# A change to a kernel

A Trainium2 kernel in raw Bass. Each change is traced through the code before it is run; then its result is given, and at the end why.

## The inputs

From the reference program:

~~~python
D_MODEL = 1024
BATCH = 1
SEQ = 256
DEPTH = 2
DEC_BATCH = 8
DEC_SEQ = 1
PAST_LEN = 2048
PAGE_SIZE = 128
SSD_HEADS = 16
SSD_HEAD_DIM = 64
SSD_INNER = SSD_HEADS * SSD_HEAD_DIM
SSD_GROUPS = 2
SSD_STATE = 128
SSD_CONV_DIM = SSD_INNER + 2 * SSD_GROUPS * SSD_STATE
CONV_WIDTH = 4
CHUNK = 128
LRU_HEADS = 16
LRU_BLOCK = 64
LRU_WIDTH = LRU_HEADS * LRU_BLOCK
LRU_C = 8.0
MIX_WIDTH = SSD_INNER + LRU_WIDTH
IN_WIDTH = SSD_INNER + SSD_CONV_DIM + SSD_HEADS + 2 * LRU_WIDTH
D_FF = 2816
N_EXPERTS = 8
TOP_K = 2
D_FF_EXPERT = 3584
N_DENSE = (DEPTH + 1) // 2
N_MOE = DEPTH // 2
EPS = 1e-6
kernel_name = "hymba_ssd_rglru_moe_step"
~~~

The reference program's inputs, by name, type and shape:

~~~text
x_prompt: float32 [1, 256, 1024]
x_sample: float32 [8, 1, 1024]
state_ssd: float32 [2, 8, 16, 64, 128]
state_ssd_conv: float32 [2, 8, 3, 1536]
state_lru: float32 [2, 8, 1024]
state_lru_conv: float32 [2, 8, 3, 1024]
ln_mix: float32 [2, 1024]
w_in: float32 [2, 1024, 4624]
ssd_conv_w: float32 [2, 4, 1536]
ssd_conv_b: float32 [2, 1536]
ssd_dt_bias: float32 [2, 16]
ssd_A_log: float32 [2, 16]
ssd_D: float32 [2, 16]
ssd_norm: float32 [2, 1024]
lru_conv_w: float32 [2, 4, 1024]
lru_conv_b: float32 [2, 1024]
lru_w_a: float32 [2, 16, 64, 64]
lru_b_a: float32 [2, 1024]
lru_w_x: float32 [2, 16, 64, 64]
lru_b_x: float32 [2, 1024]
lru_lambda: float32 [2, 1024]
lru_norm: float32 [2, 1024]
w_out: float32 [2, 2048, 1024]
ln_ffn: float32 [2, 1024]
ffn_w_gate: float32 [1, 1024, 2816]
ffn_w_up: float32 [1, 1024, 2816]
ffn_w_down: float32 [1, 2816, 1024]
moe_w_router: float32 [1, 1024, 8]
moe_w_gate: float32 [1, 8, 1024, 3584]
moe_w_up: float32 [1, 8, 1024, 3584]
moe_w_down: float32 [1, 8, 3584, 1024]
ln_final: float32 [1024]
~~~

## The kernel

This version passes the check below. Parts that the changes do not touch are left out, as marked.

~~~python
from contextlib import ExitStack
import concourse.bass as bass
from concourse import mybir
P = 128
F32 = mybir.dt.float32
F32R = mybir.dt.float32r
I32 = mybir.dt.int32
ALU = mybir.AluOpType
ACT = mybir.ActivationFunctionType
AX = mybir.AxisListType
LAYERS = 2
D = 1024
KD = D // P
TP, NB = 256, 8
T = TP + NB
Q = 128
NC = TP // Q
HEADS, HD, GROUPS, NS = 16, 64, 2, 128
CW = 4
XBC = 1536 // P
# ... lines 21 to 38 left out
SP, PE, ACTE, DVE = (mybir.EngineType.SP, mybir.EngineType.PE, mybir.EngineType.Activation, mybir.EngineType.DVE)
# ... lines 40 to 50 left out
    def add(self, bank, *name):
        assert name not in self.where, name
        self.where[name] = (bank, self.count[bank])
        self.count[bank] += 1
BA, BB, BN, Q0, Q1, Q2, Q3, Q4 = range(8)
CONV_BANKS = {"xbc": (BA, BB, Q1, Q2), "xl": (BA, BB, BN)}
OUT_BANKS = (BA, BB, Q1, Q2, Q3, Q4)
OUT_ORDER = ((0, 1), (1, 1), (2, 1), (0, 0), (3, 1), (1, 0), (2, 0), (3, 0))
DT_AT = 1
SCAL_AT = 9
# ... lines 61 to 72 stand in the diff
CHUNK_N = ROWS_P * NS
LRU_EARLY = 6
def gates_at(m):
    return (2 * m, 2 * m + 1) if m < XT // 2 else ()
def plan_fills():
    pl = BankPlan()
    tiles = [0]
    def tile(*name):
        pl.add((BA, BB)[tiles[0] % 2], *name)
# ... lines 82 to 84 left out
    for i in range(2):
        pl.add((Q0, Q3)[i], "par", i)
    for l in range(LAYERS):
        pl.add(BN, "ln_mix", l)
        for m in range(XBC):
            pl.add(CONV_BANKS["xbc"][m % 4], "xbc", l, m)
            if m == DT_AT:
                pl.add(Q3, "dt", l)
            if m == SCAL_AT:
                pl.add(Q4, "scal", l)
            if l == 0 and m == PAR_LATE_AT:
                for i in range(2):
                    pl.add((Q0, Q4)[i], "par", 2 + i)
        for m in range(XT):
            pl.add(CONV_BANKS["xl"][m % 3], "xl", l, m)
# ... lines 100 to 117 stand in the diff
            if m == 0:
                for i in range(2):
                    pl.add((BN, Q0)[i], "final", l, i)
                for g in range(GROUPS):
                    pl.add((Q2, Q3)[g], "inter", l, g)
            for mt in gates_at(m):
                pl.add(BN, "ga", l, mt)
                pl.add(Q0, "gx", l, mt)
        for m in range(XT):
# ... lines 127 to 137 stand in the diff
        pl.add(Q0, "ssd_norm", l, 1)
        for m in range(KD):
            pl.add(OUT_BANKS[m % 6], "out", l, m)
        pl.add(BN, "ln_ffn", l)
        if l == 0:
# ... lines 143 to 148 left out
    pl.add(Q0, "logits")
    for t in range(3):
        for h in range(2):
            if t < 2:
                pl.add(Q1 + (2 * t + h) % 4, "hntok", t, h)
            pl.add((BA, BB)[(tiles[0] + h) % 2], "xtokf", t, h)
    pl.add(Q0, "rank")
    for i in range(2):
        pl.add(Q3 + i, "gather", i)
    return pl
PLAN = plan_fills()
def dense_units():
# ... lines 161 to 165 left out
    for l in range(LAYERS):
        whole = [(0, KD)]
        for kind, col, n in (("xbc", COL_XBC, XBC), ("xl", COL_XL, XT), ("gate", COL_GATE, XT), ("z", COL_Z, XT)):
# ... lines 169 to 200 left out
def trunk(nc, a, o):
    with ExitStack() as ctx:
        def sb(name, shape, dt=F32):
            return ctx.enter_context(nc.sbuf_tensor(name, shape, dt))
        def sem(name):
            return ctx.enter_context(nc.semaphore(name))
# ... lines 207 to 211 left out
        causal = sb("causal", [P, P])
        before = sb("before", [P, P])
        iota = sb("iota", [P, P])
        low_index = sb("low_index", [P, NE, NE])
        valid = sb("valid", [P, 3])
# ... lines 217 to 222 stand in the diff
        w_router = sb("w_router", [P, KD, NE])
        par = sb("par", [P, LAYERS, PCOLS])
        dt_bias = sb("dt_bias", [HEADS, LAYERS])
        a_neg = sb("a_neg", [HEADS, LAYERS])
        d_skip = sb("d_skip", [HEADS, LAYERS])
        decay8 = sb("decay8", [P, LAYERS, XT])
        ndecay8 = sb("ndecay8", [P, LAYERS, XT])
        w_dt = sb("w_dt", [P, KD, HEADS])
# ... lines 231 to 234 left out
        dts = sb("dts", [HEADS, 6, T])
        DT, DTA, CUM, DEC, WDEC = 4, 5, 0, 1, 2
        sdt = sb("sdt", [HEADS, 2 * NB + 1])
        diag = sb("diag", [HEADS, HEADS])
        tok = sb("tok", [P, 7, HEADS])
        ecum = sb("ecum", [P, HEADS])
        hexp = sb("hexp", [P, XT, NB + 1])
        sdx = sb("sdx", [P, XT, NB])
        cs_t = sb("cs_t", [P, 2, XBC, NB])
# ... lines 244 to 249 left out
        at = [0]
        space = [arena]
        def carve(*shape):
            n = 1
            for s in shape:
                n *= s
            ap = space[0][:, at[0]:at[0] + n]
            at[0] += n
            names = "abcd"[:len(shape)]
            if len(shape) == 1:
                return ap
            return ap.rearrange(f"p ({' '.join(names)}) -> p {' '.join(names)}",
                                **{k: s for k, s in zip(names, shape)})
        seg_at = at[0]
# ... lines 264 to 266 left out
        sam_dx = carve(NB, HEADS)
        sam_da = carve(NB, HEADS)[0:HEADS]
        at[0] = seg_at + HEADS * NC * Q - XBC * P
        crow = carve(XBC * P)
        at[0] = seg_at
        seg = carve(HEADS, NC, Q)
        dtx = carve(NC, HEADS, HD)
        dtxe_at = at[0]
        dtxe = carve(NC, HEADS, HD)
        at[0] = dtxe_at
        ytok1 = carve(NC, HEADS, HD)[:, 1]
        at[0] = dtxe_at
        state_third = carve(ROWS_P, NS)
        at[0] = dtxe_at + NC * HEADS * HD
        xc = carve(XBC, T)
        ig_at = at[0]
        ig = carve(XT, T)
        at[0] = ig_at
        hrow = carve(XT * P)
        at[0] = ig_at + XT * T
        mix_at = at[0]
        xlc = carve(XT, T)
        rg = carve(XT, T)
        ysz_at = at[0]
        ysz = carve(XT, T)
        at[0] = ysz_at
        ht0 = carve(HEADS * HD)
        btok = carve(NC, GROUPS, NS)
        cbm = carve(NC, GROUPS, Q)
        at[0] = ysz_at + XT * T
        ygl_at = at[0]
        ygl = carve(XT, T)
        th_at = at[0]
        th = carve(XT, T)
        at[0] = th_at
        lrow = carve(XT * P)
        stf = carve(XT, NS)
        at[0] = th_at + XT * T
        sq = th
# ... lines 306 to 312 stand in the diff
        at[0] = dtxe_at
        par_in = carve(14, P)
        mixer_ctx.close()
        ffn_ctx = ExitStack()
        def ffn(name, *shape, dt=F32R):
# ... lines 318 to 336 left out
        at[0] = 0
# ... lines 338 to 360 left out
        assert at[0] <= 14100, at[0]
# ... lines 362 to 368 left out
        full = [sem(f"full{i}") for i in range(8)]
# ... lines 370 to 378 left out
        st_landed = [sem(f"st_landed{i}") for i in range(STATE_BUFS)]
        st_stored = [sem(f"st_stored{i}") for i in range(STATE_BUFS)]
        dve_step = sem("dve_step")
# ... lines 382 to 394 left out
        ecum_ready = sem("ecum_ready")
        segexp_ready = sem("segexp_ready")
        seg_done = sem("seg_done")
        lru_exp = sem("lru_exp")
        mult_arg = sem("mult_arg")
# ... lines 400 to 406 stand in the diff
        sin_ready = sem("sin_ready")
        sbc_ready = sem("sbc_ready")
        ysq_ready = sem("ysq_ready")
        lsq_ready = sem("lsq_ready")
        mix_ready = sem("mix_ready")
# ... lines 412 to 453 left out
        def st_view(t, l, q):
            return t[l].rearrange("b h p n -> (b h) p n")[:, ROWS_P * q:ROWS_P * q + ROWS_P, :]
        def fill(*name):
            return PLAN.where[name]
# ... lines 458 to 475 left out
        G_BANK, U_BANK, T_BANK, S_BANK = BA, BB, BN, Q0
        TAIL_BANKS = (BA, BB, BN, Q0)
        Y_BANKS, X_BANKS = (Q1, Q2), (Q3, Q4)
# ... lines 479 to 482 left out
        def unit_used(eng, j):
            if j in HALVES:
                eng.wait_ge(half_used, HALVES.index(j) + 1)
            else:
                b, n = fill(*UNITS[SPLIT[j]][5])
                eng.wait_ge(full[b], n + 1)
# ... lines 489 to 495 left out
        def chunk_count(l, q):
            return l * chunks_of(q % STATE_BUFS) + q // STATE_BUFS + 1
        def states_stored(eng, l):
            for q in range(STATE_BUFS):
                eng.wait_ge(st_stored[q], 16 * (l + 1) * chunks_of(q))
# ... lines 501 to 507 left out
        def load_parameters(eng, l):
            np_loads = 0
            def rows(view, tile, r0, n):
# ... lines 511 to 514 left out
            for name, src in (("ln_mix", "ln_mix"), ("conv_b", "ssd_conv_b"), ("ssd_norm", "ssd_norm"),
# ... lines 516 to 518 left out
                rows(v, 7 * l, PA[name], v.shape[0])
            rows(a["ssd_conv_w"][l].rearrange("k (m p) -> (k m) p", p=P), 7 * l, PA["conv_w"], CW * XBC)
            rows(a["lru_conv_w"][l].rearrange("k (m p) -> (k m) p", p=P), 7 * l + 1, PB["lconv_w"], CW * XT)
            rows(one("lru_conv_b"), 7 * l + 1, PB["lconv_b"], XT)
            rows(a["state_lru"][l].rearrange("b (m p) -> (b m) p", p=P), 7 * l + 1, PB["h0"], NB * XT)
            cs = a["state_ssd_conv"][l].rearrange("b k (m p) -> (b k m) p", p=P)
            for i in range(3):
                rows(cs[96 * i:96 * i + 96], 7 * l + 2 + i, 0, 96)
            cl = a["state_lru_conv"][l].rearrange("b k (m p) -> (b k m) p", p=P)
            for i in range(2):
                rows(cl[96 * i:96 * i + 96], 7 * l + 5 + i, 0, 96)
            assert np_loads == PAR_LOADS
        @block.sync
        def _(sp):
            load_parameters(sp, 0)
            for i, (w, l, k0, kn, c, last, cols) in enumerate(UNITS):
                if i - RING in SPLIT:
                    sp.wait_ge(flo_ready, SPLIT.index(i - RING) + 1)
                elif i >= RING:
                    b, n = fill(*UNITS[i - RING][5])
                    sp.wait_ge(full[b], n + 1)
# ... lines 540 to 570 left out
        def _(pool):
# ... lines 572 to 574 left out
            nc.gpsimd.affine_select(out=ident[:, :], in_=ident[:, :], compare_op=ALU.not_equal, fill=1.0, base=0,
# ... lines 576 to 584 left out
            for dst, src, op, fill_with, base, pattern, mult in (
# ... lines 586 to 589 left out
                nc.gpsimd.affine_select(out=dst, in_=src, compare_op=op, fill=fill_with, base=base,
                                        pattern=pattern, channel_multiplier=mult).then_inc(consts_ready, 1)
            nc.gpsimd.memset(mean_g[:, :], 1.0 / 512).then_inc(consts_ready, 1)
            pool.dma_start(w_router[:, :, :], a["moe_w_router"][0].rearrange("(k p) e -> p k e", p=P)
                           ).then_inc(heads_landed, 16)
            ssd_p, conv_p, lru_p, lconv_p, ssd_s, conv_s, lru_s, lconv_s = o[2:]
            pool.dma_start(conv_s[:, :, 0:2, :], a["state_ssd_conv"][:, :, 1:3, :]).then_inc(copies_out, 16)
            pool.dma_start(lconv_s[:, :, 0:2, :], a["state_lru_conv"][:, :, 1:3, :]).then_inc(copies_out, 16)
# ... lines 598 to 624 stand in the diff
                    pool.wait_ge(full[b], n + 1)
                    b, n = fill("dt", l - 1)
                    pool.wait_ge(full[b], n + 1)
                    b, n = fill("fd", KD - 1)
                    pool.wait_ge(full[b], n + 1)
                else:
                    pool.wait_ge(zeroed, 1)
                pool.dma_start(w_dt[:, :, :], a["w_in"][l, :, COL_DT:COL_DT + HEADS].rearrange(
# ... lines 633 to 638 left out
                for q in range(2):
                    if l:
                        pool.wait_ge(st_stored[q], 16 * l * chunks_of(q))
                    load_states(l, q)
                pool.wait_ge(xc_ready, 13 * l + 13)
                for i in range(2):
                    spread = sam_bc[:, i, :].rearrange("p (b g j) -> p b g j", b=NB, g=GROUPS)
                    tiles = xc[:, XT + 2 * i:XT + 2 * i + 2, TP:T].rearrange("p g b -> p b g")
                    nc.gpsimd.tensor_copy(spread, tiles.unsqueeze(3).broadcast_to([P, NB, GROUPS, HEADS // GROUPS])
# ... lines 648 to 661 stand in the diff
                pool.dma_start(conv_p[l, 0], crow[0:3, :]).then_inc(rows_out, 16)
                pool.dma_start(conv_s[l, :, 2, :], crow[3:11, :]).then_inc(rows_out, 16)
                pool.dma_start(lconv_p[l, 0], lrow[0:3, :]).then_inc(rows_out, 16)
                pool.dma_start(lconv_s[l, :, 2, :], lrow[3:11, :]).then_inc(rows_out, 16)
                for i in range(2):
                    b, n = fill("final", l, i)
# ... lines 668 to 683 stand in the diff
                pool.dma_start(lru_p[l], hrow[0:1, :]).then_inc(hrows_out, 16)
                pool.dma_start(lru_s[l], hrow[1:9, :]).then_inc(hrows_out, 16)
            pool.wait_ge(hrows_out, LAYERS * 32)
            b, n = fill("logits")
            pool.wait_ge(evac[b], n + 1)
# ... lines 689 to 703 left out
        def _(pe):
            def begin(*name):
                b, n = fill(*name)
# ... lines 707 to 709 left out
            def done(ins, *name):
                ins.then_inc(full[fill(*name)[0]], 1)
            def evacuated(*name):
                b, n = fill(*name)
                pe.wait_ge(evac[b], n + 1)
# ... lines 715 to 753 left out
            def scalars(l):
                out = begin("scal", l)
                pe.wait_ge(scal_ready, l + 1)
                for c in range(NC):
                    for i, row in enumerate((DT, CUM, WDEC)):
                        flip(out[:, (3 * c + i) * HEADS:(3 * c + i + 1) * HEADS], dts[:, row, c * Q:(c + 1) * Q])
                mm(out[:, 96:112], ones[0:HEADS, :], diag[:, :])
                n = NB + 1
                for mt in range(XT):
                    for i in range(2):
                        h = 2 * mt + i
                        ins = mm(out[i * HD:(i + 1) * HD, 112 + n * mt:112 + n * mt + n],
                                 ident[0:HEADS, h:h + 1].to_broadcast([HEADS, HD]), sdt[:, NB:2 * NB + 1])
# ... lines 767 to 775 left out
            def conv_rows(l, i):
                out = begin("rows", l, i)
                src = raw if i < 3 else xlraw
                for q in range(4):
                    m = 4 * i + q if i < 3 else 4 * (i - 3) + q
                    ins = flip(out[0:11, q * P:(q + 1) * P], src[:, m, :])
                done(ins, "rows", l, i)
# ... lines 783 to 831 left out
            for l in range(LAYERS):
# ... lines 833 to 837 left out
                for m in range(XBC):
                    project(("xbc", l, m), l, m, "xbc", lambda k: hn[:, k], KD, normed(m == 0, 16 * l))
                    if m == DT_AT:
                        out = begin("dt", l)
                        pe.wait_ge(wdt_landed, 16 * (l + 1))
                        for k in range(KD):
                            ins = mm(out[0:HEADS, 0:T], w_dt[:, k, :], hn[:, k], start=k == 0, stop=k == KD - 1)
# ... lines 845 to 849 left out
                for m in range(XT):
                    project(("xl", l, m), l, m, "xl", lambda k: hn[:, k], KD)
                    if m == 1:
                        pe.wait_ge(xc_ready, 13 * l + 13)
                        for c in range(NC):
                            for h in range(2):
                                out = begin("xtok", l, c, h)
                                for i in range(4):
                                    ins = flip(out[:, i * P:(i + 1) * P], xc[:, 4 * h + i, c * Q:(c + 1) * Q])
                                done(ins, "xtok", l, c, h)
                    if m == 2:
                        sample_inputs(l)
                    if m == 3:
                        out = begin("btok", l)
                        for c in range(NC):
                            for g in range(GROUPS):
                                i = 2 * c + g
                                ins = flip(out[:, i * P:(i + 1) * P], xc[:, XT + g, c * Q:(c + 1) * Q])
                        done(ins, "btok", l)
                    if m == 4:
                        out = begin("cb", l)
                        for c in range(NC):
                            for g in range(GROUPS):
                                i = 2 * c + g
                                ins = mm(out[:, i * P:(i + 1) * P], xc[:, XT + g, c * Q:(c + 1) * Q],
                                         xc[:, XT + 2 + g, c * Q:(c + 1) * Q])
                        done(ins, "cb", l)
                    if m == 5:
                        evacuated("btok", l)
                        for c in range(NC):
                            for h in range(2):
                                evacuated("xtok", l, c, h)
                        for c in range(NC):
                            for g in range(GROUPS):
# ... lines 884 to 892 stand in the diff
                for m in range(XT):
                    project(("gate", l, m), l, m, "gate", lambda k: hn[:, k], KD)
                    out = begin("cum", l, m)
                    for i in range(2):
                        h = 2 * m + i
                        ins = mm(out[:, i * TP:(i + 1) * TP], ident[0:HEADS, h:h + 1].to_broadcast([HEADS, P]),
                                 dts[:, CUM, 0:TP])
                    done(ins, "cum", l, m)
                    if m == 0:
                        for i in range(2):
                            out = begin("final", l, i)
                            evacuated("state", l, 1, i)
                            for q in range(4):
                                ins = flip(out[:, q * P:(q + 1) * P], htf[:, (4 * i + q) * P:(4 * i + q + 1) * P])
                            done(ins, "final", l, i)
                        for g in range(GROUPS):
                            out = begin("inter", l, g)
                            evacuated("state", l, 0, g)
                            done(mm(out[:, :], xc[:, XT + 2 + g, Q:2 * Q], ht0[:, 512 * g:512 * g + 512]), "inter", l, g)
                        pe.wait_ge(conv_ready, 2 * l + 2)
                        pe.wait_ge(gatew_landed, 64 * (l + 1))
                    for mt in gates_at(m):
                        evacuated("xl", l, mt)
# ... lines 916 to 921 left out
                for m in range(XT):
# ... lines 923 to 925 left out
                    if m == LRU_AT:
# ... lines 927 to 932 left out
                        out = begin("ysam", l)
                        pe.wait_ge(sum_ready, STATE_CHUNKS * (l + 1))
                        heads = ident[:, :].rearrange("p (b m i) -> p i m b", b=NB, i=2)
                        for i in range(2):
                            ins = mm(out[i * HD:(i + 1) * HD, 0:XT * NB], sam_y[:, :], heads[:, i])
                        done(ins, "ysam", l)
# ... lines 939 to 942 left out
                for q, (pair, lru) in enumerate(OUT_ORDER):
                    if q == 1:
                        ssd_norm(1)
                    for m in (2 * pair, 2 * pair + 1):
                        out = begin("out", l, m) if lru else bank[fill("out", l, m)[0]]
# ... lines 948 to 1019 left out
            def gate_or_up(b, j, p, n):
                pe.wait_ge(evac[b], moe0[b] + n)
                for h in range(2):
# ... lines 1023 to 1027 left out
                    ins.then_inc(split_used if h == 0 else full[b], 1)
            def transposes(s, n):
# ... lines 1030 to 1033 left out
                ins.then_inc(full[T_BANK], 1)
# ... lines 1035 to 1052 left out
            def slots_back(j):
# ... lines 1054 to 1060 left out
                ins.then_inc(full[S_BANK], 1)
            def job(j):
                for s in range(STEPS):
# ... lines 1064 to 1075 left out
                    if 0 < s < 5:
                        pe.wait_ge(evac[S_BANK], moe0[S_BANK] + S_FILLS * j + s - 1)
                        scatter(bank[S_BANK], s - 1).then_inc(full[S_BANK], 1)
# ... lines 1079 to 1086 left out
                gather(ready, lambda ins, i: ins.then_inc(full[X_BANKS[i]], 1))
# ... lines 1088 to 1103 left out
        def _(act):
            def filled(*name):
                b, n = fill(*name)
                act.wait_ge(full[b], n + 1)
                return bank[b]
            def evacd(ins, *name):
                ins.then_inc(evac[fill(*name)[0]], 1)
            def evacuated(*name):
                b, n = fill(*name)
                act.wait_ge(evac[b], n + 1)
# ... lines 1114 to 1123 left out
            for m in range(KD):
                evacuated("x", m)
                f(sq[:, m], xT[:, m], ACT.Square).then_inc(sq_ready, 1)
            for l in range(LAYERS):
                rms(("ln_mix", l), 0)
                def tap(kind, m, rows, dst, w, b):
                    out = filled(kind, l, m)
                    f(rows[:, m, :], out[:, TP - 3:T])
                    f(dst[:, m, 0:TP], out[:, 0:TP], ACT.Identity, scale=w, bias=b).then_inc(tap_ready, 1)
                for m in range(XBC + 1):
                    if m < XBC:
                        tap("xbc", m, raw, xc, col(l, PA, "conv_w", 3 * XBC + m), col(l, PA, "conv_b", m))
                    if m > 0:
                        evacuated("xbc", l, m - 1)
# ... lines 1138 to 1147 left out
                    if m == 7:
                        act.wait_ge(dt_ready, l + 1)
                        for c in range(NC):
                            f(dts[:, DEC, c * Q:(c + 1) * Q], dts[:, CUM, c * Q:(c + 1) * Q], ACT.Exp, scale=-1.0,
                              bias=dts[:, CUM, (c + 1) * Q - 1:(c + 1) * Q])
# ... lines 1153 to 1162 left out
                def keep_rows(i):
                    out = filled("rows", l, i)
                    dst = crow[0:11, 512 * i:512 * i + 512] if i < 3 else lrow[0:11, 512 * (i - 3):512 * (i - 3) + 512]
                    evacd(f(dst, out[0:11, :]), "rows", l, i)
                for m in range(XT):
                    tap("xl", m, xlraw, xlc, col(l, PB, "lconv_w", 3 * XT + m), col(l, PB, "lconv_b", m))
                    if m == 3:
                        evacd(f(btok.rearrange("p c g n -> p (c g n)"), filled("btok", l)[:, :]), "btok", l)
                    if m == 2:
                        evacd(f(sam_in[:, :], filled("sin", l)[:, 0:HD + 2 * NS + 1]), "sin", l)
                    if m == 6:
# ... lines 1174 to 1182 stand in the diff
                        evacd(f(ygl[:, m, :], filled("gate", l, m)[:, 0:T]), "gate", l, m)
                    if m == 0:
                        evacuated("scal", l)
                        f(ecum[:, :], tok[:, 4, :], ACT.Exp).then_inc(ecum_ready, 1)
                        for i in range(2):
# ... lines 1188 to 1196 left out
                    if m > 0:
                        evacuated("cum", l, m - 1)
# ... lines 1199 to 1203 left out
                        if pair:
                            evacuated("ga", l, pair[1])
                            evacuated("gx", l, pair[1])
# ... lines 1207 to 1215 left out
                for i in range(2):
                    evacuated("gate", l, XT - 1 - i)
# ... lines 1218 to 1227 left out
                for m in range(XT):
# ... lines 1229 to 1231 left out
                    if m == 2:
                        filled("yT", l, 3)
                        high_weights(OUT[l][0])
                    if m == LRU_AT:
# ... lines 1236 to 1238 left out
                        act.wait_ge(st_stored[2], 16 * (l + 1) * chunks_of(2))
# ... lines 1240 to 1251 left out
                for q, j in enumerate(OUT[l]):
                    pair, lru = OUT_ORDER[q]
                    def out_squares():
                        for m in (2 * pair, 2 * pair + 1):
                            evacuated("out", l, m)
# ... lines 1257 to 1293 left out
            def used(j, p):
# ... lines 1295 to 1302 left out
                else:
                    b = G_BANK if mat == "g" else U_BANK
                    act.wait_ge(full[b], moe0[b] + n)
# ... lines 1306 to 1326 left out
            def job(j, more):
                for p in range(SPLITS, PER_JOB + SPLITS):
# ... lines 1329 to 1334 left out
                    if (mat, h) == ("g", 1):
                        if s > 0:
                            act.wait_ge(full[T_BANK], moe0[T_BANK] + n)
                            f(at_hi[:, (s - 1) % 2], bank[T_BANK][:, :]).then_inc(at_hi_ready, 1)
                        f(act_g[:, s % 2, :], bank[G_BANK][:, :], ACT.Silu).then_inc(evac[G_BANK], 1)
                    if (mat, s, h) == ("d", STEPS - 2, 1):
                        act.wait_ge(full[T_BANK], moe0[T_BANK] + n + 2)
                        f(at_hi[:, (STEPS - 1) % 2], bank[T_BANK][:, :]).then_inc(at_hi_ready, 1)
                        for i, b in enumerate(X_BANKS):
                            act.wait_ge(full[b], moe0[b] + j + 1)
# ... lines 1345 to 1373 left out
        def _(dve):
            steps = [0]
            V = nc.vector
            def link(ins):
                steps[0] += 1
                ins.then_inc(dve_step, 1)
                dve.wait_ge(dve_step, steps[0])
            def filled(*name):
                b, n = fill(*name)
                dve.wait_ge(full[b], n + 1)
                return bank[b]
            def evacd(ins, *name):
                ins.then_inc(evac[fill(*name)[0]], 1)
            def evacuated(*name):
                b, n = fill(*name)
                dve.wait_ge(evac[b], n + 1)
            def stt(out, in0, scalar, in1, op0=ALU.mult, op1=ALU.add):
                return V.scalar_tensor_tensor(out=out, in0=in0, scalar=scalar, in1=in1, op0=op0, op1=op1)
            def tt(out, in0, in1, op):
                return V.tensor_tensor(out, in0, in1, op)
            def over(ap, *shape):
                return ap.unsqueeze(len(ap.shape)).broadcast_to(list(ap.shape) + list(shape))
            def softplus_tail(u, w, lw):
                link(V.tensor_scalar(w, w, -1.0, TINY, ALU.add, ALU.add))
                link(V.reciprocal(w, w))
                link(stt(lw, lw, TINY, w, ALU.add, ALU.mult))
# ... lines 1400 to 1402 left out
            def keep_parameters(l):
# ... lines 1404 to 1410 left out
                for g in (2 * l, 2 * l + 1):
                    evacuated("par", g)
# ... lines 1413 to 1416 left out
            tt(pair_id[:, :], ident[:, 0:HD], ident[:, HD:P], ALU.add)
            for i in range(2):
                for p0 in range(2):
                    V.memset(half_of[HD * p0:HD * p0 + HD, i:i + 1], float(p0 == i))
            link(V.tensor_tensor_scan(iota[:, :], ones[:, :], ones[:, :], -1.0, ALU.mult, ALU.add))
            def normed(name, l, gain):
                evacuated(*name)
                link(V.reciprocal(rs[:, 0, :], rs[:, 0, :]))
                for k in range(KD):
                    stt(hn[:, k, :], xT[:, k, :], col(l, PA, gain, k), rs[:, 0, :], ALU.mult, ALU.mult
                        ).then_inc(hn_ready, 1)
            def conv(l, kind, dst, table, w, tiles, m):
                taps = XBC if kind == "xl" else 0
                dve.wait_ge(tap_ready, (XBC + XT) * l + taps + m + 1)
                out = bank[fill(kind, l, m)[0]]
                for d in range(1, CW):
                    v = dst[:, m, d:TP]
                    ins = stt(v, out[:, 0:TP - d], col(l, table, w, (CW - 1 - d) * tiles + m), v)
# ... lines 1435 to 1437 left out
            def conv_sample(l, src, dst, table, w, b, tiles, state):
                c0 = (0 if table is PA else PA_ROWS)
                cols = lambda name, i: par[:, l, c0 + table[name] + i:c0 + table[name] + i + tiles]
                t0, t1 = cs_t[:, 0, 0:tiles, :], cs_t[:, 1, 0:tiles, :]
                link(tt(t0, state(l, 0), over(cols(w, 0), NB), ALU.mult))
                for k in range(1, CW):
                    x = state(l, k) if k < CW - 1 else src[:, :, 3:11]
# ... lines 1445 to 1463 stand in the diff
                stt(ig[:, two, :], ig[:, two, :], 1.0, xlc[:, two, :], ALU.add, ALU.mult)
                dve.wait_ge(lru_exp, XT * l + 2 * k + 2)
                link(tt(rs[:, 0:2, :], rg[:, two, :], rg[:, two, :], ALU.mult))
                ins = stt(th[:, two, :], rs[:, 0:2, :], 1.0, th[:, two, :], ALU.add, ALU.mult)
# ... lines 1468 to 1475 left out
            for l in range(LAYERS):
                normed(("ln_mix", l), l, "ln_mix")
                for m in range(XBC):
                    conv(l, "xbc", xc, PA, "conv_w", XBC, m)
                    if m == 2:
                        out = filled("dt", l)
                        evacd(V.tensor_scalar(dts[:, 0, :], out[0:HEADS, 0:T], dt_bias[:, l:l + 1], None, ALU.add), "dt", l)
                        evacuated("dt", l)
                        stt(dts[:, 1, :], dts[:, 0, :], -1.0, dts[:, 0, :], ALU.mult, ALU.min).then_inc(dt_arg, 1)
# ... lines 1485 to 1490 left out
                    if m == 5:
                        dve.wait_ge(dt_ln, l + 1)
                        softplus_tail(dts[:, 1, :], dts[:, 2, :], dts[:, 3, :])
                        link(stt(dts[:, DT, :], dts[:, 0, :], 0.0, dts[:, 3, :], ALU.max, ALU.add))
                        link(V.tensor_scalar(dts[:, DTA, :], dts[:, DT, :], a_neg[:, l:l + 1], None, ALU.mult))
                        for c in range(NC):
                            ins = V.tensor_tensor_scan(dts[:, CUM, c * Q:(c + 1) * Q], ones[0:HEADS, :],
                                                       dts[:, DTA, c * Q:(c + 1) * Q], 0.0, ALU.mult, ALU.add)
# ... lines 1499 to 1504 left out
                    if l == 0 and m == 7:
                        stt(lam_t[:, 0], lam, -1.0, lam, ALU.mult, ALU.min).then_inc(lam_step, 1)
                    if m == 8:
                        dve.wait_ge(dec_ready, l + 1)
                        tt(dts[:, WDEC, 0:TP], dts[:, DT, 0:TP], dts[:, DEC, 0:TP], ALU.mult)
                        V.tensor_scalar(diag[:, :], ident[0:HEADS, 0:HEADS], dts[:, 3, 0:1], None, ALU.mult
# ... lines 1511 to 1514 left out
                    if m == 10:
                        out = filled("scal", l)
                        V.tensor_copy(tok[:, :, :], out[:, 0:112].rearrange("p (i h) -> p i h", h=HEADS))
# ... lines 1518 to 1520 left out
                        evacuated("scal", l)
# ... lines 1522 to 1529 left out
                for m in range(XT):
                    conv(l, "xl", xlc, PB, "lconv_w", XT, m)
                    if m == 0:
                        dve.wait_ge(xc_ready, 13 * l + 13)
                        link(tt(sdx[:, :, :], xc[:, 0:XT, TP:T], hexp[:, :, 0:NB], ALU.mult))
                        tt(sam_dx.rearrange("p b (m i) -> p b m i", i=2), over(sdx.rearrange("p m b -> p b m"), 2),
                           half_of[:, :].unsqueeze(1).unsqueeze(1).broadcast_to([P, NB, XT, 2]), ALU.mult)
                        tt(sam_da[:, :, :], over(sdt[:, 0:NB], HEADS),
                           ident[0:HEADS, 0:HEADS].unsqueeze(1).broadcast_to([HEADS, NB, HEADS]), ALU.mult
                           ).then_inc(sin_ready, 1)
                    if m == 2:
                        for c in range(NC):
                            for h in range(2):
                                out = filled("xtok", l, c, h)[:, :].rearrange("p (h d) -> p h d", d=HD)
                                tt(dtx[:, c, 8 * h:8 * h + 8, :], out, over(tok[:, 3 * c, 8 * h:8 * h + 8], HD), ALU.mult)
                                evacd(tt(dtxe[:, c, 8 * h:8 * h + 8, :], out,
                                         over(tok[:, 3 * c + 2, 8 * h:8 * h + 8], HD), ALU.mult), "xtok", l, c, h)
# ... lines 1547 to 1654 left out
                if l == 0:
# ... lines 1656 to 1658 left out
                    for i, j in enumerate(FFN):
                        w, last = UNITS[SPLIT[j]][0], UNITS[SPLIT[j]][5]
                        if w == "ffn_w_up":
                            for m in (last[1] - 1, last[1]):
# ... lines 1663 to 1665 left out
                                tt(rs[:, 1 + m % 2, :], silu_t[:, m % 2, :], filled("fu", m)[:, 0:T], ALU.mult
                                   ).then_inc(evac[fill("fu", m)[0]], 1)
# ... lines 1668 to 1771 left out
            def job(j, more):
                for p in range(SPLITS, PER_JOB + SPLITS):
# ... lines 1774 to 1779 left out
                    if (mat, h) == ("u", 1):
                        dve.wait_ge(evac[G_BANK], moe0[G_BANK] + n + 1)
                        dve.wait_ge(full[U_BANK], moe0[U_BANK] + n + 1)
                        tt(act_h[:, s % 2, :], act_g[:, s % 2, :], bank[U_BANK][:, :], ALU.mult
                           ).then_inc(evac[U_BANK], 1)
                    if (mat, h) == ("d", 1) and s < 5:
                        dve.wait_ge(full[S_BANK], moe0[S_BANK] + j * S_FILLS + s + 1)
# ... lines 1787 to 1824 left out
            for i, t in enumerate((2, 0, 1)):
# ... lines 1826 to 1828 left out
                stt(outt[r, t, :], acc[r, t, :], ssum[r, t:t + 1], gfin[r, :], ALU.mult, ALU.mult).then_inc(y_ready, 1)
# ... lines 1830 to 1840 left out
    arrays, ins, outs = {}, {}, []
# ... lines 1842 to 1844 left out
        ins[name] = nc.dram_tensor(f"in_{name}", v.shape, mybir.dt.from_np(v.dtype), kind="ExternalInput").ap()
# ... lines 1846 to 1850 left out
~~~

## The check

Each version is built for the chip and then run in the instruction-level simulator with its race detector on. The run must end, and the outputs must be finite and agree with the reference within bounds. A version can fail by a data race, a semaphore race, a deadlock, NaN or inf, wrong values, a read of memory that it has not written, or a refusal by the build. The simulator fills memory that was never written with NaN and refuses most reads of bytes that still belong to an earlier tile.

## Change 1, to the kernel above

~~~diff
--- before.py
+++ after.py
@@ -61,12 +61,11 @@
 INTRA_AT = 1
 LRU_AT = 3
 SSD_NORM_AT = 6
-ADVANCE_AT = {("xl", 3): 0, ("xl", 5): 1, ("xl", 7): 2, ("gate", 1): 3, ("gate", 2): 4, ("gate", 3): 5, ("gate", 5): 6,
-              ("gate", 6): 7}
-SUM_AT = {("xl", 4): 0, ("xl", 6): 1, ("gate", 0): 2, ("gate", 2): 3, ("gate", 4): 4, ("gate", 5): 5, ("gate", 7): 6,
-          ("gate", 8): 7}
-PROD_OF = (0, 0, 0, 1, 0, 1, 0, 1)
-PROD_BEFORE = {q: max(x for x in range(q) if PROD_OF[x] == PROD_OF[q]) for q in (1, 2, 4, 5, 6, 7)}
+CHUNK_AT = {("xl", 4): 0, ("xl", 6): 1, ("gate", 0): 2, ("gate", 1): 3, ("gate", 2): 4, ("gate", 3): 5, ("gate", 4): 6,
+            ("gate", 6): 7}
+EARLY_CHUNKS = 3
+PIECE = 2
+XTOK_BANKS = (Q1, Q2, Q3, Q0)
 STATE_CHUNKS = 8
 STATE_BUFS = 3
 ROWS_P = HD // STATE_CHUNKS
@@ -100,18 +99,17 @@
             if m == 1:
                 for c in range(NC):
                     for h in range(2):
-                        pl.add(Q1 + 2 * c + h, "xtok", l, c, h)
+                        pl.add(XTOK_BANKS[2 * c + h], "xtok", l, c, h)
             if 2 <= m <= 4:
-                pl.add(Q0, ("sin", "btok", "cb")[m - 2], l)
+                pl.add((Q4, Q1, Q2)[m - 2], ("sin", "btok", "cb")[m - 2], l)
             if m == 5:
                 for c in range(NC):
                     for g in range(GROUPS):
-                        pl.add(Q1 + 2 * c + g, "state", l, c, g)
+                        pl.add(XTOK_BANKS[2 * c + g], "state", l, c, g)
             if m == 6:
-                for i in range(2):
-                    pl.add((Q0, BN)[i], "rows", l, i)
-        for i in range(2, 5):
-            pl.add((Q2, Q3, Q4)[i - 2], "rows", l, i)
+                pl.add(BN, "rows", l, 0)
+        for i in range(1, 5):
+            pl.add(XTOK_BANKS[i - 1], "rows", l, i)
         for m in range(XT):
             pl.add((BA, BB)[m % 2], "gate", l, m)
             pl.add(Q1 + m % 4, "cum", l, m)
@@ -127,11 +125,11 @@
             pl.add((BA, BB)[m % 2], "z", l, m)
             if m == INTRA_AT:
                 for i in range(4):
-                    pl.add(Q1 + i, "yT", l, i)
+                    pl.add(XTOK_BANKS[i], "yT", l, i)
             if m == LRU_AT:
                 for i in range(2):
                     pl.add(Q2 + i, "hrows", l, i)
-                pl.add(Q0, "ysam", l)
+                pl.add(Q4, "ysam", l)
                 pl.add(BN, "lru_norm", l)
             if m == SSD_NORM_AT:
                 pl.add(BN, "ssd_norm", l, 0)
@@ -217,6 +215,7 @@
         sam_tmp = sb("sam_tmp", [P, CHUNK_N])
         sam_in = sb("sam_in", [P, HD + 2 * NS + 1])
         sam_y = sb("sam_y", [P, HD])
+        sam_cb = sb("sam_cb", [P, 1])
         pair_id = sb("pair_id", [P, HD])
         half_of = sb("half_of", [P, 2])
         eps = sb("eps", [P, 1])
@@ -306,7 +305,14 @@
         state_pair = carve(2, ROWS_P, NS)
         states = [state_pair[:, 0], state_pair[:, 1], state_third]
         htf = carve(HEADS * HD)
-        prods = [t.rearrange("p (r n) -> p r n", n=NS) for t in (sam_tmp[:, :], htf)]
+        term = sam_tmp.rearrange("p (r n) -> p r n", n=NS)
+        at_top = at[0]
+        at[0] = seg_at + HEADS // 4 * NC * Q
+        prod_early = carve(ROWS_P, NS)
+        at[0] = at_top
+        prod_late = htf.rearrange("p (r n) -> p r n", n=NS)
+        def prod_of(q):
+            return prod_early if q < EARLY_CHUNKS else prod_late
         assert at[0] <= 27200, at[0]
         at[0] = 0
         x_in = carve(3, D)
@@ -400,7 +406,6 @@
         mult_ready = sem("mult_ready")
         h_ready = sem("h_ready")
         st_new = sem("st_new")
-        half_done = sem("half_done")
         prod_ready = sem("prod_ready")
         tmp_ready = sem("tmp_ready")
         sum_ready = sem("sum_ready")
@@ -598,27 +603,33 @@
             def load_states(l, q):
                 pool.dma_start(states[q % STATE_BUFS], st_view(a["state_ssd"], l, q)
                                ).then_inc(st_landed[q % STATE_BUFS], 16)
-            sam_b, sam_c = (sam_in[:, HD + i * NS:HD + (i + 1) * NS].unsqueeze(1).broadcast_to([P, ROWS_P, NS])
-                            for i in range(2))
-            def state_term(l, q):
-                if q in PROD_BEFORE:
-                    pool.wait_ge(sum_ready, STATE_CHUNKS * l + PROD_BEFORE[q] + 1)
+            def pieces(out, in0, in1):
+                for r in range(0, ROWS_P, PIECE):
+                    ins = nc.gpsimd.tensor_tensor(out[:, r:r + PIECE], in0[:, r:r + PIECE], in1[:, r:r + PIECE], ALU.mult)
+                return ins
+            def chunk(l, q):
+                n = STATE_CHUNKS * l + q
+                sam_b, sam_c = (sam_in[:, HD + i * NS:HD + (i + 1) * NS].unsqueeze(1).broadcast_to([P, ROWS_P, NS])
+                                for i in range(2))
+                st = states[q % STATE_BUFS]
+                if n:
+                    pool.wait_ge(st_new, n)
+                if q:
+                    pool.dma_start(st_view(ssd_s, l, q - 1), states[(q - 1) % STATE_BUFS]
+                                   ).then_inc(st_stored[(q - 1) % STATE_BUFS], 16)
+                if q == EARLY_CHUNKS - 1:
+                    b, k = fill("state", l, NC - 1, GROUPS - 1)
+                    pool.wait_ge(full[b], k + 1)
+                    load_states(l, q)
                 pool.wait_ge(st_landed[q % STATE_BUFS], 16 * chunk_count(l, q))
                 dx = sam_in[:, ROWS_P * q:ROWS_P * q + ROWS_P].unsqueeze(2).broadcast_to([P, ROWS_P, NS])
-                nc.gpsimd.tensor_tensor(prods[PROD_OF[q]], dx, sam_b, ALU.mult).then_inc(tmp_ready, 1)
-            def state_out(l, q):
-                n = STATE_CHUNKS * l + q
-                pool.wait_ge(st_new, n + 1)
-                st = states[q % STATE_BUFS]
-                pool.dma_start(st_view(ssd_s, l, q), st).then_inc(st_stored[q % STATE_BUFS], 16)
-                prod = prods[PROD_OF[q]]
-                nc.gpsimd.tensor_tensor(prod, st, sam_c, ALU.mult).then_inc(prod_ready, 1)
-                pool.wait_ge(prod_ready, n + 1)
-                nc.gpsimd.tensor_tensor(prod[:, :, 0:NS // 2], prod[:, :, 0:NS // 2], prod[:, :, NS // 2:NS], ALU.add
-                                        ).then_inc(half_done, 1)
-                if q + STATE_BUFS < STATE_CHUNKS:
-                    pool.wait_ge(st_stored[q % STATE_BUFS], 16 * chunk_count(l, q))
-                    load_states(l, q + STATE_BUFS)
+                pieces(term, dx, sam_b).then_inc(tmp_ready, 1)
+                if n:
+                    pool.wait_ge(sum_ready, n)
+                pieces(prod_of(q), st, sam_c).then_inc(prod_ready, 1)
+                if q and q - 1 + STATE_BUFS < STATE_CHUNKS:
+                    pool.wait_ge(st_stored[(q - 1) % STATE_BUFS], 16 * chunk_count(l, q - 1))
+                    load_states(l, q - 1 + STATE_BUFS)
             for l in range(LAYERS):
                 if l:
                     b, n = fill("gx", l - 1, XT - 1)
@@ -648,14 +659,8 @@
                                           ).then_inc(sbc_ready, 1)
                 b, n = fill("sin", l)
                 pool.wait_ge(evac[b], n + 1)
-                for q in range(2):
-                    state_term(l, q)
-                    state_out(l, q)
-                b, n = fill("state", l, NC - 1, GROUPS - 1)
-                pool.wait_ge(full[b], n + 1)
-                load_states(l, 2)
-                state_term(l, 2)
-                state_out(l, 2)
+                for q in range(EARLY_CHUNKS):
+                    chunk(l, q)
                 for i in range(5):
                     b, n = fill("rows", l, i)
                     pool.wait_ge(evac[b], n + 1)
@@ -668,16 +673,11 @@
                     pool.wait_ge(evac[b], n + 1)
                 pool.dma_start(ssd_p[l, 0].rearrange("(m b) p n -> (b p) m n", b=2), stf[:, :, :]
                                ).then_inc(final_out, 16)
-                state_term(l, 3)
-                state_term(l, 4)
-                state_out(l, 3)
-                state_term(l, 5)
-                state_out(l, 4)
-                state_out(l, 5)
-                state_term(l, 6)
-                state_term(l, 7)
-                state_out(l, 6)
-                state_out(l, 7)
+                for q in range(EARLY_CHUNKS, STATE_CHUNKS):
+                    chunk(l, q)
+                q = STATE_CHUNKS - 1
+                pool.wait_ge(st_new, STATE_CHUNKS * (l + 1))
+                pool.dma_start(st_view(ssd_s, l, q), states[q % STATE_BUFS]).then_inc(st_stored[q % STATE_BUFS], 16)
                 for i in range(2):
                     b, n = fill("hrows", l, i)
                     pool.wait_ge(evac[b], n + 1)
@@ -884,9 +884,8 @@
                                 out = begin("state", l, c, g)
                                 done(mm(out[:, :], btok[:, c, g, :], dtxe[:, c, 8 * g:8 * g + 8, :]), "state", l, c, g)
                     if m == 6:
-                        for i in range(2):
-                            conv_rows(l, i)
-                for i in range(2, 5):
+                        conv_rows(l, 0)
+                for i in range(1, 5):
                     if i == 4:
                         pe.wait_ge(tap_ready, (XBC + XT) * (l + 1))
                     conv_rows(l, i)
@@ -1174,9 +1173,8 @@
                         for g in range(GROUPS):
                             evacd(f(ht0[:, 512 * g:512 * g + 512], filled("state", l, 0, g)[:, :]), "state", l, 0, g)
                     if m == 7:
-                        for i in range(2):
-                            keep_rows(i)
-                for i in range(2, 5):
+                        keep_rows(0)
+                for i in range(1, 5):
                     keep_rows(i)
                 for m in range(XT + 1):
                     if m < XT:
@@ -1445,19 +1443,26 @@
                     link(tt(t1, x, over(cols(w, k * tiles), NB), ALU.mult))
                     link(tt(t0, t0, t1, ALU.add))
                 tt(dst[:, :, TP:T], t0, over(cols(b, 0), NB), ALU.add).then_inc(conv_ready, 1)
-            def advance(l, q):
-                dve.wait_ge(tmp_ready, STATE_CHUNKS * l + q + 1)
+            def sample_states(l, phase, m):
+                if (phase, m) not in CHUNK_AT:
+                    return
+                q = CHUNK_AT[phase, m]
+                n = STATE_CHUNKS * l + q
                 st = states[q % STATE_BUFS]
-                stt(st, st, sam_in[:, HD + 2 * NS:HD + 2 * NS + 1], prods[PROD_OF[q]]).then_inc(st_new, 1)
-            def sum_state(l, q):
-                dve.wait_ge(half_done, STATE_CHUNKS * l + q + 1)
-                V.reduce_sum(sam_y[:, ROWS_P * q:ROWS_P * q + ROWS_P], prods[PROD_OF[q]][:, :, 0:NS // 2], AX.X
-                             ).then_inc(sum_ready, 1)
-            def sample_states(l, phase, m):
-                if (phase, m) in ADVANCE_AT:
-                    advance(l, ADVANCE_AT[phase, m])
-                if (phase, m) in SUM_AT:
-                    sum_state(l, SUM_AT[phase, m])
+                if q == 0:
+                    evacuated("sin", l)
+                    both = cs_t.rearrange("p a m b -> p (a m b)")[:, 0:NS]
+                    link(tt(both, sam_in[:, HD:HD + NS], sam_in[:, HD + NS:HD + 2 * NS], ALU.mult))
+                    link(V.reduce_sum(sam_cb[:, :], both, AX.X))
+                dve.wait_ge(tmp_ready, n + 1)
+                dve.wait_ge(prod_ready, n + 1)
+                stt(st, st, sam_in[:, HD + 2 * NS:HD + 2 * NS + 1], term).then_inc(st_new, 1)
+                ins = V.reduce_sum(sam_y[:, ROWS_P * q:ROWS_P * q + ROWS_P], prod_of(q), AX.X)
+                if q < STATE_CHUNKS - 1:
+                    ins.then_inc(sum_ready, 1)
+                else:
+                    link(V.tensor_scalar(sam_y[:, :], sam_y[:, :], sam_in[:, HD + 2 * NS:HD + 2 * NS + 1], None, ALU.mult))
+                    stt(sam_y[:, :], sam_in[:, 0:HD], sam_cb[:, :], sam_y[:, :]).then_inc(sum_ready, 1)
             def lru_factors(l, k):
                 two = slice(2 * k, 2 * k + 2)
                 evacuated("gx", l, 2 * k + 1)
~~~

### Trace

1. Hunks in order.
- Constants: `ADVANCE_AT`, `SUM_AT` and `PROD_OF` go; `CHUNK_AT`, `EARLY_CHUNKS = 3`, `PIECE = 2` and `XTOK_BANKS = (Q1, Q2, Q3, Q0)` come.
- Plan: xtok and state use `XTOK_BANKS`; sin is in Q4, btok in Q1, cb in Q2; rows 0 is in BN and rows 1..4 in Q1, Q2, Q3, Q0.
- Plan: yT uses `XTOK_BANKS`; ysam is in Q4.
- New SBUF tensor `sam_cb [P, 1]`.
- Arena: `term` views `sam_tmp`; `prod_early` lies inside seg, `prod_late` on `htf`.
- `half_done` is removed.
- Pool: `chunk(l, q)` replaces `state_term` and `state_out`, and its calls change.
- PE and ACT: only rows 0 is handled inside the xl loop.
- DVE: `sample_states` does the update, the sum and, at q = 7, a final correction of `sam_y`.

2. Bank fill order. In xl, PE issues xtok (m=1), sin (2), btok (3), cb (4), state (5), rows 0 (6), rows 1..4 after the loop. The plan adds them in that order. Q1 gets xtok 0, btok, state(0,0), rows 1, cum 0. Q2 gets xtok 1, cb, state(0,1), rows 2, inter 0 and cum 1. Plan and PE both put inter in the m == 0 block, before cum 1. Q0 gets xtok 3, state(1,1), rows 4, final 1, then gx. BN gets xl 5, then rows 0 after xl 6 (BA), then xl 7 (BB), final 0. Counts agree. The PE code for yT and cb evacuation is partly left out; the shown accesses look up banks through `fill`.

3. `prod_early`: offset 4·2·128 = 1024 floats into seg, size 8·128 = 1024, so 1024..2047. `crow` starts at 4096 − 1536 = 2560: no overlap. `sam_dx` and `sam_da` are 128 floats each near the start of seg; lines 264 to 266 are left out, so that total cannot be formed. The last early chunk is q = 2, consumed by DVE at `("gate", 0)`. Offset 1024 is head 4, whose cum is fill m = 2, issued later. The writer of seg is not printed, so nothing further is decided there. `at[0] = at_top` restores the allocation point.

4. `prod_late` is `htf`. Chunk 3 runs after Pool's waits for evac of both final fills. PE read `htf` for those transposes before they were filled, so the WAR closes. q = 3 at `("gate", 1)` is where the removed schedule also advanced chunk 3, so no earlier wait on final is introduced.

5. Semaphores, layer 0.
- q = 0: Pool waits st_landed 16, increments tmp_ready to 1 and prod_ready to 1. DVE waits both, raises st_new to 1 and sum_ready to 1.
- q = 1: `pool.wait_ge(st_new, 1)`, store of state 0, term rewritten, `sum_ready` 1 awaited, prod rewritten. It then waits st_stored[0] at 16 and loads chunk 3 into buffer 0.
- q = 2: stores 1, waits for PE's last state fill before `load_states(l, 2)` onto dtxe, then reloads buffer 1 with chunk 4.
- q = 5: stores 4, loads 7 into buffer 1. q = 6 and 7 load nothing.
- After q = 7: st_new 8, store 7. Layer 1 starts with n = 8, and both counters reach 8.
No cycle appears between the two: of Pool's chunks each DVE chunk needs only its own, and of DVE's chunks Pool needs only the previous one.

6. Does Pool read st while DVE updates it? Pool reads st for the product before prod_ready n+1, and DVE has `dve.wait_ge(prod_ready, n + 1)` before the `stt` on st. Closed. Only the last piece of each four increments. The Trainium skill (GPSIMD reference) says an instruction's completion needs all eight cores; each core works through its shares in turn, and pieces write disjoint rows, so no piece reads another's output.

7. Arithmetic. The product now uses the old state, so the sum is s·C. The result should be a·(s·C) + dx·(B·C). The end code multiplies `sam_y` by column HD + 2·NS and adds `sam_in[:, 0:HD]` times `sam_cb`. That matches, over 64 columns. The values are right if the reads are ordered.

8. `sam_cb`: `both` takes 128 of the 2·12·8 = 192 floats of `cs_t`. The product is under `link`, the `reduce_sum` into `sam_cb` is under `link`, and between conv_sample's last read of `cs_t` and the new write DVE passes later `link` waits, such as the one on `sdx`. DVE waits `evacuated("sin", l)` before reading `sam_in`. Operands are SBUF fp32 with a [P,1] scalar: legal. Closed.

9. `sam_y` at q = 7. The sequence on DVE is:
`ins = V.reduce_sum(sam_y[:, ROWS_P * q:ROWS_P * q + ROWS_P], prod_of(q), AX.X)`, writing columns 56..63; then, in the else branch,
`link(V.tensor_scalar(sam_y[:, :], sam_y[:, :], ...))`, reading columns 0..63.
Is there any wait between them? For q < 7 `ins` gets sum_ready. For q = 7 `ins` gets no increment at all, and `link` waits only after the `tensor_scalar` has been issued. So columns 56..63 are read with nothing ordering the read behind the write.
Columns 0..55 are safe: before prod_ready 8 Pool waited sum_ready 7, and DVE waits prod_ready 8. The last eight columns have no such path.

10. Could queue order on one engine cover it? The Trainium skill (VectorE page, on the DRAIN) warns that it does not make a same-engine read-after-write safe, and that consecutive ops with no semaphore measured stale reads. The kernel's own helper exists for this: `softplus_tail` links every dependent step, and this same hunk links `both` before its `reduce_sum`. The final `stt` after the `tensor_scalar` is ordered by `link`; only the reduce is not. The gap is present on every schedule and in both layers.

11. Remaining: PE waits `sum_ready` at 8(l+1), met by the final `stt` after the linked step. ACT's wait for st_stored[2] needs chunks 2 and 5, stored in chunks 3 and 6, well before LRU_AT in the z phase. Growth in SBUF is one [P,1] tensor. No deadlock or refusal found.

12. Weighing: bank moves, counts, algebra and buffer reuse hold on the printed lines. The unlinked `reduce_sum` followed at once by a `tensor_scalar` over the same `sam_y` columns is a certain unordered read-after-write. The race detector should report it at layer 0, chunk 7, before values are compared.

Verdict before the run: it fails with a data race (chance of passing: 6 in 100).

### Result

The version failed with a data race.

~~~text
RaceCondition: Single-core race (core 0)
READ(sam_y) without proper synchronization with prior op WRITE(sam_y) which is DVE instruction #225, but this READ is only synchronized with DVE instructions through #217.
Prior Instruction I-9625 : DVE TensorReduce out=[dt.float32@sam_y_set+56:[[64, 128], [1, 8]]] in=[dt.float32@arena_set+26080:[[27200, 128], [128, 8], [1, 128]]] op=AluOpType.add axis=AxisListType.X 
Current Instruction I-9626 : DVE TensorScalarPtr out=[dt.float32@sam_y_set:[[64, 128], [1, 64]]] in=[dt.float32@sam_y_set:[[64, 128], [1, 64]], dt.float32@sam_in_set+320:[[321, 128], [1, 1]]] op0=AluOpType.mult reverse0=False op1=AluOpType.bypass reverse1=False apply_transpose=False is_tensor_scalar_addr=False is_scalar_tensor_tensor=False is_tensor_tensor_scan=False negate_second_output=False  update:S[dve_step]++1
~~~

## Trying a fix

Step 9 found this fault: I-9625, DVE #225, is the unlinked `reduce_sum` at q = 7 writing `sam_y` from +56, and I-9626 is the `tensor_scalar`, synchronized only through #217. The repair must make DVE wait for that reduce's completion before the correction.

~~~diff
--- before.py
+++ after.py
@@ -1462,4 +1462,5 @@
                     ins.then_inc(sum_ready, 1)
                 else:
+                    link(ins)
                     link(V.tensor_scalar(sam_y[:, :], sam_y[:, :], sam_in[:, HD + 2 * NS:HD + 2 * NS + 1], None, ALU.mult))
                     stt(sam_y[:, :], sam_in[:, 0:HD], sam_cb[:, :], sam_y[:, :]).then_inc(sum_ready, 1)
~~~

`link(ins)` gives the last reduce a `dve_step` increment and a wait before the `tensor_scalar` issues. The count stays right because `link` advances `steps[0]` itself, and `sum_ready` still gains eight per layer. No space changes. Columns 0 to 55 were ordered already. The remaining risk is a fault hidden behind this one, mainly `prod_early` inside `seg`, whose writers are not printed, or a layer 1 reuse; that weighs little. Chance of passing: 87 in 100.

The patched version passed the check.

The run confirms that one completion wait removes the reported race and that no other fault shows in the simulator; the patched version was not run on a chip. The patch cures the fault and adds only the order that the dependent read needs. The whole change stays.

## Why change 1 failed

A DVE instruction may read what an earlier DVE instruction wrote only after an explicit drain of DVE or a wait that covers that write's completion, made directly or by way of another engine, as for columns 0 to 55. The rule comes from the message and the kernel's `link` discipline; the Trainium skill's VectorE page agrees. Before the change the chunk sums in `sam_y` had no reader on DVE in the printed lines: `sum_state` put `sum_ready` on the reduce itself, and PE waited for it.

On a chip the VectorE page measured stale same-engine reads with no semaphore between: a `tensor_copy` of the tail of the tile just written read its last columns stale. Here the last eight columns written are read by the very next op. That exact pair was not run on a chip, but the code breaks the page's rule, so harm is likely.

The trace in hindsight. The forecast was right. Step 9 decided it, and step 10 tied it to the measured stale reads; both hold.

Step 3 left the writer of seg open, since those lines are left out; steps 2 and 11 also rested partly on unprinted code. The patched version, which adds only `link(ins)`, passed, so the simulator found no fault in those places. The trace named no second fault.

To carry over. When the result of a DVE instruction gains a consumer on DVE, check on each branch that the producer, or a DVE compute instruction issued after it and before the consumer, carries an increment that is waited for, directly or by way of another engine, before the consumer is issued, or that an explicit drain of DVE stands between the two. A wait for the consumer's own increment comes too late.
